# A change to a kernel

A Trainium2 kernel in raw Bass. Each change is traced through the code before it is run; then its result is given, and at the end why.

## The inputs

From the reference program:

~~~python
D_MODEL = 1024
BATCH = 1
SEQ = 1024
DEPTH = 1
DEC_BATCH = 1
DEC_SEQ = 256
PAST_LEN = 128
GRID_W = 64
D_MIX = D_MODEL
NA_HEADS = 8
NA_HEAD_DIM = D_MIX // 2 // NA_HEADS
NA_KH = 8
NA_KW = 16
DIFF_HEADS = 4
DIFF_HALF_DIM = D_MIX // 2 // DIFF_HEADS // 2
DIFF_V_DIM = 2 * DIFF_HALF_DIM
W_NA = NA_HEADS * NA_HEAD_DIM
W_DIFF = DIFF_HEADS * DIFF_V_DIM
D_IN = 3 * W_NA + 3 * W_DIFF
Q_BLOCK = 128
T5_BUCKETS = 32
T5_MAX_DIST = 128
N_EXPERTS = 16
CAPACITY_FACTOR = 2
D_EXPERT = 2816
EPS = 1e-6
kernel_name = 'hymba_na_diff_ec_encoder'
_drawn_inputs = setup_inputs
def setup_inputs(seed: int = 0) -> dict:
    key = jax.random.key(seed)
    ks = jax.random.split(key, 20)
    f32 = jnp.float32
    nrm = lambda k, shape, s: (jax.random.normal(k, shape, f32) * s)
    return {
        'x_prompt': nrm(ks[0], (BATCH, SEQ, D_MODEL), 1.0),
        'x_sample': nrm(ks[1], (DEC_BATCH, DEC_SEQ, D_MODEL), 1.0),
        'mix_norm_w': 1.0 + nrm(ks[2], (DEPTH, D_MODEL), 0.02),
        'w_in': nrm(ks[3], (DEPTH, D_MODEL, D_IN), D_MODEL ** -0.5),
        'na_rpb': nrm(ks[4], (DEPTH, NA_HEADS, 2 * NA_KH - 1, 2 * NA_KW - 1), 0.2),
        'na_norm_w': 1.0 + nrm(ks[5], (DEPTH, NA_HEAD_DIM), 0.02),
        't5_table': nrm(ks[6], (T5_BUCKETS, DIFF_HEADS), 0.2),
        'lambda_q1': nrm(ks[7], (DEPTH, DIFF_HALF_DIM), 0.1),
        'lambda_k1': nrm(ks[8], (DEPTH, DIFF_HALF_DIM), 0.1),
        'lambda_q2': nrm(ks[9], (DEPTH, DIFF_HALF_DIM), 0.1),
        'lambda_k2': nrm(ks[10], (DEPTH, DIFF_HALF_DIM), 0.1),
        'subln_w': 1.0 + nrm(ks[11], (DEPTH, DIFF_V_DIM), 0.02),
        'w_out': nrm(ks[12], (DEPTH, D_MIX, D_MODEL), D_MIX ** -0.5),
        'ffn_norm_w': 1.0 + nrm(ks[13], (DEPTH, D_MODEL), 0.02),
        'w_router': nrm(ks[14], (DEPTH, D_MODEL, N_EXPERTS), D_MODEL ** -0.5),
        'w_gate': nrm(ks[15], (DEPTH, N_EXPERTS, D_MODEL, D_EXPERT), D_MODEL ** -0.5),
        'w_up': nrm(ks[16], (DEPTH, N_EXPERTS, D_MODEL, D_EXPERT), D_MODEL ** -0.5),
        'w_down': nrm(ks[17], (DEPTH, N_EXPERTS, D_EXPERT, D_MODEL), D_EXPERT ** -0.5),
        'final_norm_w': 1.0 + nrm(ks[18], (D_MODEL,), 0.02),
    }
def setup_inputs(seed=0):
    import zlib
    import numpy as np
    out = dict(_drawn_inputs(seed))
    spreads = {}
    factors = {'na_norm_w': 3.61,
     'lambda_k1': 189.248,
     'lambda_q2': 6.619,
     'lambda_k2': 8.0,
     'subln_w': 5.106,
     'ffn_norm_w': 4.322,
     'final_norm_w': 24.401,
     'lambda_q1': 64.0}
    for name, (base, spread) in spreads.items():
        noise = np.random.default_rng([zlib.crc32(name.encode()), seed]).standard_normal(out[name].shape)
        drawn = base * np.exp(spread * noise) if base else spread * noise
        out[name] = __import__('jax').numpy.asarray(drawn.astype(out[name].dtype))
    for name, factor in factors.items():
        out[name] = (out[name] * factor).astype(out[name].dtype)
    return out
~~~

## The kernel

This version passes the check below. Parts that the changes do not touch are left out, as marked.

~~~python
import math
import numpy as np
import concourse.bass as bass
from concourse import mybir
from concourse.alu_op_type import AluOpType as ALU
F32 = mybir.dt.float32
F32R = mybir.dt.float32r
BF16 = mybir.dt.bfloat16
U32 = mybir.dt.uint32
ACT = mybir.ActivationFunctionType
AX_X = mybir.AxisListType.X
P = 128
D = 1024
KT = D // P
NPR, NSA = 1024, 256
T = NPR + NSA
TT = T // P
TPR = NPR // P
# ... lines 19 to 23 left out
NE, FF = 16, 2816
# ... lines 25 to 28 left out
SCALE = 0.125
LAMBDA_INIT = 0.8 - 0.6 * math.exp(0.0)
MASKED = -1e30
BIG = 3e38
# ... lines 33 to 53 left out
def attention_fills():
    n, turn, out = 2 * TT, {}, {}
    for a, b in ((0, NAS), (NAS, STEPS)):
        for s in range(a, b + 2):
            if a <= s - 1 < b:
                turn[s - 1] = n
# ... lines 60 to 63 left out
    return turn, out, n
F_X = 0
F_TURN, F_OUT, F_WO = attention_fills()
# ... lines 67 to 101 left out
FIN_GROUPS = ((7,), (8,), (9,), (0, 1), (2,), (3, 4), (5, 6))
FIN_ORDER = tuple(t for g in FIN_GROUPS for t in g)
SQUARES_AT = {14: (7,), 18: (8,), GU + 1: (9,), NPC - 6: (0, 1, 2), NPC - 5: (3, 4), NPC - 4: (5, 6)}
# ... lines 105 to 112 stand in the diff
    large = 8 + (np.log(np.maximum(n, 1).astype(np.float32) / np.float32(8))
                 / np.float32(math.log(16)) * np.float32(8)).astype(np.int32)
    b = np.where(rel > 0, 16, 0) + np.where(n < 8, n, np.minimum(large, 15))
# ... lines 116 to 119 left out
        self.eng, self.sem, self.n, self.base = eng, sem, 0, 0
# ... lines 121 to 123 left out
    def wait(self):
        self.eng.wait_ge(self.sem, self.base + self.n)
# ... lines 126 to 130 left out
def build(nc, x_prompt, x_sample, mix_norm_w, w_in, na_rpb, na_norm_w, t5_table, lambda_q1,
# ... lines 132 to 156 left out
    K = 1024
    BASE = (nc.sbuf_base + 63) // 64 * 64
    top = [0]
    def at(name, shape, dt, off):
        size = int(np.prod(shape[1:])) * (2 if dt == BF16 else 4)
        top[0] = max(top[0], off + size)
        return nc.alloc_sbuf_tensor_at(name, list(shape), dt, offset=BASE + off)
# ... lines 164 to 211 left out
    identf = after("identf", [P, P], F32)
# ... lines 213 to 217 left out
    rsx = after("rsx", [P, 2 * TT], F32)
    nmax = after("nmax", [P, 2 * TT], F32)
    lsum = after("lsum", [P, 2, TT, 2], F32)
# ... lines 221 to 223 left out
    rl1 = after("rl1", [P, TT], F32)
# ... lines 225 to 236 left out
    h2t = at("h2t", [P, D], F32, 112 * K)
    x2t = at("x2t", [P, D], F32, 116 * K)
    h2T = at("h2T", [P, KT, P], F32, 120 * K)
    fwb = at("fwb", [P, D], F32, 124 * K)
# ... lines 241 to 246 left out
    cutoff = at("cutoff", [NE, 1], F32, 73 * K + 512)
    places = at("places", [P, 2, TT, NE], F32, 74 * K + 512)
    top2 = at("top2", [NE, P], F32, 74 * K)
# ... lines 250 to 256 stand in the diff
    row_le = at("row_le", [P, P], BF16, 78 * K + 128)
    row_lt = at("row_lt", [P, P], BF16, 78 * K + 384)
    less_col = at("less_col", [P, 1], F32, 78 * K + 640)
    g_rest = at("g_rest", [P, TT, NE], F32, 79 * K)
    place[0] = R0
    aff = after("aff", [P, TT, NE], F32)
# ... lines 263 to 278 left out
    X = at("X", [P, KT, 2 * CT], F32R, 85 * K)
# ... lines 280 to 302 left out
    S = nc.alloc_psum_tensor("S", [P, 2, 1024], F32)
    PT = nc.alloc_psum_tensor("PT", [P, 2, 512], F32)
    OG = nc.alloc_psum_tensor("OG", [P, 2, 512], F32)
    O, G = OG[:, 0, :], OG[:, 1, :]
    x_banks = [PT[:, 0, :], PT[:, 1, :], O, G]
# ... lines 308 to 315 left out
    def sem(name):
        return nc.alloc_semaphore(name)
# ... lines 318 to 330 left out
    turned, turned_hi, turned_copied = sem("turned"), sem("turned_hi"), sem("turned_copied")
# ... lines 332 to 343 left out
    exp_done, mixed = sem("exp_done"), sem("mixed")
    y_rest_stored = [sem(f"y_rest_stored{n}") for n in range(3)]
    out_ready, out_read = sem("out_ready"), sem("out_read")
# ... lines 347 to 353 stand in the diff
    aff_ps, cutoff_ps, chosen_ready, pos_ps = sem("aff_ps"), sem("cutoff_ps"), sem("chosen_ready"), sem("pos_ps")
    ng_ready, parts_ready = sem("ng_ready"), sem("parts_ready")
    wrt_in = sem("wrt_in")
# ... lines 357 to 366 left out
    xturned, x_hi, x_split, x_b = sem("xturned"), sem("x_hi"), sem("x_split"), sem("x_b")
# ... lines 368 to 380 left out
    wo_fill = {key: F_WO + 2 * n for n, key in enumerate(wo_order)}
# ... lines 382 to 406 left out
    with nc.Block() as block:
        @block.sync
        def _(sp):
# ... lines 410 to 419 left out
            def x_tile(t):
                if t >= 4:
                    sp.wait_ge(turned, 2 * (t - 3))
# ... lines 423 to 428 left out
            with nc.allow_non_contiguous_dma(reason="128 elements of the T5 table, turned"):
# ... lines 430 to 495 left out
            def x_again(t):
                if t >= 2:
                    sp.wait_ge(x2_ready, t - 1)
                sp.dma_start(xt[:, t % 2, :], octet(xp, xs, t)).then_inc(xt_in[t % 2], 16)
            def mixed_rows(t):
                if t < 2:
                    x_again(t)
                if t >= 2:
                    sp.wait_ge(turned, wo_fill["y", t - 2] + 2)
# ... lines 505 to 517 left out
            sp.dma_start(fwb[:, :], row_of_all(ffn_norm_w[0], D)).then_inc(wrt_in, 16)
            with nc.allow_non_contiguous_dma(reason="rows of 16 of the router"):
                sp.dma_start(wrt[:, :, :], wr.rearrange("(k p) e -> p k e", p=P)).then_inc(wrt_in, 16)
            for t in range(2, TT):
                mixed_rows(t)
            sp.wait_ge(turned, wo_fill["y", TT - 1] + 2)
# ... lines 524 to 550 left out
            sp.wait_ge(h2_stored, 16 * TT)
        @block.tensor
        def _(pe):
            def turn(f, blocks):
                if f >= 2:
                    pe.wait_ge(turned_copied, f - 1)
                for m, src in enumerate(blocks):
                    mm = pe.transpose(PT[0:src.shape[1], f % 2, m * P:(m + 1) * P], src, identf[:, :])
                mm.then_inc(turned, 1)
# ... lines 560 to 596 left out
            def scores(s):
# ... lines 598 to 603 left out
                if s < NAS:
                    kt0, nk = na_window(t)
                    k0, chunks = kt0 * P, [(0, 0, nk)]
                else:
                    k0, nk = df_keys(t)
# ... lines 609 to 625 left out
            def turn_exps(s, fills):
# ... lines 627 to 632 left out
                for n in fills:
                    if blocks[4 * n:4 * n + 4]:
                        turn(F_TURN[s] + n, blocks[4 * n:4 * n + 4])
            def values(s):
                j, t = s // TT, s % TT
                cols = slice(j % JOBS * P, j % JOBS * P + P)
                pe.wait_ge(turned_copied, fill_end(s))
                if s:
                    pe.wait_ge(out_read, s)
                if s < NAS:
                    kt0, nb = na_window(t)[0], na_blocks(t)
                    for b in range(nb):
                        for hf in range(2):
                            mm = pe.matmul(O[64 * hf:64 * hf + 64, 0:P],
                                           V[:, kt0 + b, cols.start + 64 * hf:cols.start + 64 * hf + 64],
                                           PTs[:, hf * nb + b, :], start=(b == 0), stop=(b == nb - 1))
                else:
                    k0, nk = df_keys(t)
                    for b in range(nk // P):
                        mm = pe.matmul(O[:, 0:P], PTs[:, b, :], V[:, k0 // P + b, cols],
                                       start=(b == 0), stop=(b == nk // P - 1))
                mm.then_inc(out_ready, 1)
            def out_turn(s):
                pe.wait_ge(out_read, s + 1)
                turn(F_OUT[s], [oTs[:, :]])
            pe.wait_ge(ident_ready, 1)
            def x_tile_turn(t):
                pe.wait_ge(normed, t + 1)
                for c in range(2):
                    turn(2 * t + c, [xin[t % 4][:, b * P:(b + 1) * P] for b in range(4 * c, 4 * c + 4)])
            x_tile_turn(0)
            for t in range(TT):
# ... lines 665 to 668 left out
                pe.wait_ge(turned_copied, 2 * (t + 1))
# ... lines 670 to 718 left out
            turn_exps(STEPS - 1, (0, 1))
            values(STEPS - 2)
            def y_turn(t):
# ... lines 722 to 727 stand in the diff
                        pe.wait_ge(scores_read, 2 * STEPS)
                    if t >= 2:
                        pe.wait_ge(mixed_read, t - 1)
                    pe.wait_ge(turned_copied, wo_fill["y", t] + 2)
                cols = slice(c * 512, (c + 1) * 512)
# ... lines 733 to 738 stand in the diff
                    mm.then_inc(mixed_ready, 1)
# ... lines 740 to 746 stand in the diff
                for k in range(KT):
# ... lines 748 to 758 stand in the diff
                for m in range(n):
                    pe.matmul(S[:, 0, 512:1024], one[:, :], one[:, :].unsqueeze(1).to_broadcast([P, 4, P]),
                              start=True, stop=True, skip_group_check=True)
            y_turn(0)
# ... lines 763 to 785 stand in the diff
            pe.wait_ge(chosen_ready, 1)
            ranks = S[:, 1, 0:2 * TT * NE].rearrange("p (m t e) -> p m t e", m=2, t=TT)
            def count(out, mat, what, first=False, last=False):
                return pe.matmul(out, mat[:, :], what, start=first, stop=last, skip_group_check=True)
            count(S[:, 1, 0:2 * TT * NE], tri, chosen[:, :, :, :].rearrange("p m t e -> p (m t e)"), first=True)
            for t in range(TPR):
                if t + 1 < TPR:
                    n = TPR - t - 1
                    count(ranks[:, 0, t + 1:TPR, :], one, chosen[:, 0, t, :].unsqueeze(1).to_broadcast([P, n, NE]))
                    count(ranks[:, 1, t + 1:TPR, :], row_le, chosen[:, 1, t, :].unsqueeze(1).to_broadcast([P, n, NE]))
                if t:
                    count(ranks[:, 1, 0:t, :], row_lt, chosen[:, 1, t, :].unsqueeze(1).to_broadcast([P, t, NE]))
                count(ranks[:, 1, 0:TPR, :], one, chosen[:, 0, t, :].unsqueeze(1).to_broadcast([P, TPR, NE]))
            for t in range(TPR, TT):
                if t + 1 < TT:
                    count(ranks[:, :, t + 1:TT, :], one,
                          chosen[:, :, t, :].unsqueeze(2).to_broadcast([P, 2, TT - t - 1, NE]))
                mm = count(ranks[:, 1, TPR:TT, :], one,
                           chosen[:, 0, t, :].unsqueeze(1).to_broadcast([P, TT - TPR, NE]), last=t == TT - 1)
            mm.then_inc(pos_ps, 1)
            def index_list(n):
# ... lines 807 to 809 left out
                for t in range(TPR):
                    pe.matmul(PT[:, 0, 0:PARTS], oh[:, t, :], NG[:, t, job(n - 1), 0:PARTS].rearrange("p a b -> p (a b)"),
                              start=(t == 0), stop=(t == TPR - 1))
                for t in range(2):
                    mm = pe.matmul(PT[:, 0, 8:8 + PARTS], ohs[:, t, :],
# ... lines 815 to 817 left out
            def x_turn(q, b):
                for m in range(2):
                    d = 2 * q + m
                    mm = pe.transpose(x_banks[b][:, m * CP:(m + 1) * CP], xe[:, d * P:(d + 1) * P], identf[:, :])
                if q % 2 == 0:
                    mm = pe.transpose(x_banks[b][:, 2 * CP:2 * CP + 4 * CS], xsm[:, q // 2, :], identf[:, :])
                mm.then_inc(xturned, 1)
            def y_turn(e, q):
                for m in range(2):
                    mm = pe.transpose(PT[:, q % 2, m * P:(m + 1) * P], yTe[:, (2 * q + m) % 4, :], identf[:, :])
                if e == NE - 1:
                    for m in range(2):
                        mm = pe.transpose(PT[0:CS, q % 2, 256 + m * P:256 + (m + 1) * P],
                                          yTs[:, (2 * q + m) % 4, :], identf[:, :])
                elif q % 2:
                    mm = pe.transpose(PT[:, 1, 2 * CP:2 * CP + 4 * CS], yTs[:, :, :].rearrange("p c n -> p (c n)"),
                                      identf[:, :])
                mm.then_inc(yturned, 1)
            stay_busy(8)
            pe.wait_ge(parts_ready, 2)
            index_list(1)
            stay_busy(28)
# ... lines 840 to 847 left out
            def gate_and_up(e, k0):
                for k in (k0, k0 + 1):
                    pe.wait_ge(rounded, e * NPC + k + 1)
                    if k >= 3:
                        pe.wait_ge((gate_added, up_added)[(k - 3) % 2], e * PAIRS + (k - 3) // 2 + 1)
                    elif e:
                        pe.wait_ge(ysum_ready, (e - 1) * KT + 2 * k + 4)
# ... lines 855 to 861 stand in the diff
                    for m in range(2):
                        for kt in range(KT):
                            mm = low(out[:, m, :], wlk[:, kt, m * P:(m + 1) * P], Xb[:, kt, :], kt == KT - 1)
# ... lines 865 to 911 left out
            def next_x_turn(e, q):
                if q < 2:
                    pe.wait_ge(y_copied, 4 * e)
                else:
# ... lines 916 to 923 stand in the diff
                            gate_and_up(e, k - 1)
                    elif k == GU + HALF:
                        down(e, (k, k + 1), (0, 1))
# ... lines 927 to 947 left out
                    if k == GU + HALF + 1:
                        for q in (0, 1):
                            pe.wait_ge(ysum_ready, e * KT + 2 * q + 2)
                            if e + 1 < NE:
                                pe.wait_ge(x_split, 4 * (e + 1) + q + 3)
# ... lines 953 to 960 left out
        def _(act):
            def va_round(w):
                act.wait_ge(va_in[w], 16)
                act.activation(va_h[w][:, :, :], va_st[w][:, :, :], ACT.Copy).then_inc(va_rounded, 1)
            def w_round(n, parts=(0, 1)):
# ... lines 966 to 985 left out
                for m in parts:
                    k = slice(m * KT // 2, (m + 1) * KT // 2)
                    act.activation(dst[:, k, :], w_st[:, k, :], ACT.Copy).then_inc(w_rounded, 1)
            def wo_round(m):
                act.wait_ge(wo_in[m % 3], 16 * (m // 3 + 1))
                act.activation(wo_h[:, 2 * m:2 * m + 2, :], wo_st[m % 3][:, :, :], ACT.Copy).then_inc(wo_rounded, 1)
            def h_round(t):
                for c in range(2):
                    f = F_X + 2 * t + c
                    act.wait_ge(turned, f + 1)
                    act.activation(hT_h[:, 4 * c:4 * c + 4, t * P:(t + 1) * P],
                                   PT[:, f % 2, :].rearrange("p (k n) -> p k n", k=4),
                                   ACT.Copy).then_inc(turned_hi, 1)
# ... lines 999 to 1015 left out
            act.activation(lam_s[:, 2:4], lam_s[:, 0:2], ACT.Exp).then_inc(lam_exp, 1)
            act.wait_ge(F_out, 16)
            def proj_round(j, c):
                i, t0, ln = CHUNK[c]
                act.wait_ge(fill_ready, CHUNKS * j + c + 1)
                act.activation((Kh[j % 2] if i else Qh)[:, t0:t0 + ln], OG[:, 1 if j else c % 2, 0:ln], ACT.Copy,
                               scale=(1.0 if i else SCALE)).then_inc(fill_hi, 1)
# ... lines 1023 to 1030 left out
            def exps(s, hf):
# ... lines 1032 to 1036 left out
                act.activation(e, e, ACT.Exp, scale=-1.0, bias=nmax[:, col:col + 1],
                               accum_out=lsum[:, j % 2, t, hf:hf + 1]).then_inc(exp_done, 1)
            def turned_copy(s):
# ... lines 1040 to 1042 left out
                for n in range(0, nb, 4):
                    m, f = min(4, nb - n), F_TURN[s] + n // 4
                    act.wait_ge(turned, f + 1)
                    act.activation(PTs[:, n:n + m, :], PT[:, f % 2, 0:m * P].rearrange("p (k n) -> p k n", n=P),
                                   ACT.Copy).then_inc(turned_copied, 1)
            def oT_copy(s):
                act.wait_ge(out_ready, s + 1)
                act.activation(oTs[:, :], O[:, 0:P], ACT.Copy).then_inc(out_read, 1)
            def na_out(s):
                f, j, t = F_OUT[s], s // TT, s % TT
                act.wait_ge(turned, f + 1)
                for hf in range(2):
                    act.activation(junk[0][:, 64 * hf:64 * hf + 64], PT[:, f % 2, 64 * hf:64 * hf + 64],
                                   ACT.Square, accum_out=sso[j % 2][:, t, hf:hf + 1])
                act.activation(o_all[j % 2][:, t, :], PT[:, f % 2, 0:P], ACT.Copy).then_inc(turned_copied, 1)
            def df_out(s):
                j, t = s // TT, s % TT
                act.wait_ge(out_ready, s + 1)
                act.activation(junk[1][:, :], O[:, 0:P], ACT.Square, accum_out=sso[j % 2][:, t, 0:1])
                act.activation(o_all[j % 2][:, t, :], O[:, 0:P], ACT.Copy).then_inc(out_read, 1)
# ... lines 1063 to 1116 left out
            def y_round(t):
                for c in range(2):
                    f = wo_fill["y", t] + c
                    act.wait_ge(turned, f + 1)
                    act.activation(yT_h[:, t % 2, 4 * c:4 * c + 4, :],
                                   PT[:, f % 2, :].rearrange("p (k n) -> p k n", k=4),
                                   ACT.Copy).then_inc(turned_hi, 1)
# ... lines 1124 to 1126 left out
            for t in range(TT + 2):
                if 1 <= t <= TT:
                    act.wait_ge(x2_ready, t)
                    if t >= 2:
                        act.wait_ge(ss2_ready, t - 1)
                    act.activation(sq2[:, :], x2t[:, :], ACT.Square,
                                   accum_out=ssx[:, TT + t - 1:TT + t]).then_inc(ss2_ready, 1)
# ... lines 1134 to 1150 stand in the diff
                    act.activation(X[:, 2 * q:2 * q + 4, CP:CT],
                                   x_banks[b][:, 2 * CP:2 * CP + 4 * CS].rearrange("p (k n) -> p k n", k=4), ACT.Copy)
                act.activation(X[:, 2 * q:2 * q + 2, 0:CP],
                               x_banks[b][:, 0:2 * CP].rearrange("p (k n) -> p k n", k=2),
                               ACT.Copy).then_inc(x_hi, 1)
            def p_round(g):
# ... lines 1157 to 1160 left out
                act.activation(piece_conv(wh, g), piece_stage(g), ACT.Copy).then_inc(rounded, 1)
            def y_copy(e, q):
# ... lines 1163 to 1166 left out
                if q % 2:
                    act.activation(ysm[:, q // 2, :], PT[:, 1, 2 * CP:2 * CP + 4 * CS], ACT.Copy,
                                   scale=gate[:, e % 2, 1:2])
                act.activation(ye[:, 256 * q:256 * q + 256], PT[:, q % 2, 0:256], ACT.Copy,
                               scale=gate[:, e % 2, 0:1]).then_inc(y_copied, 1)
# ... lines 1172 to 1177 left out
            def low_copies(e, j):
                if j < GU:
                    act.activation((glo, ulo)[j % 2][:, :, :], gu_slot(e, j)[:, :, CT:2 * CT],
                                   ACT.Copy).then_inc(lows_copied, 1)
                elif j in (GU + HALF - 1, NPC - 1):
                    for c in (0, 2):
                        act.activation(ylo[:, c:c + 2, :], down_banks(e, 4 * (j == NPC - 1) + c)[:, :, CT:2 * CT],
                                       ACT.Copy).then_inc(lows_copied, 2)
# ... lines 1186 to 1190 left out
            for e in range(NE):
                for k in range(NPC):
# ... lines 1193 to 1198 left out
                    if 1 <= k <= GU:
# ... lines 1200 to 1203 left out
                        else:
                            act.wait_ge(hidden_made, n)
                            act.activation(hx[:, j - 1:j + 1, 0:CT], hh[:, :, :], ACT.Copy).then_inc(hidden_hi, 1)
# ... lines 1207 to 1232 left out
            act.activation(xe[:, :], xw[:, :], ACT.Copy, scale=rsx[:, TT:TT + 1]).then_inc(rows_done, 1)
        @block.vector
        def _(dve):
            own = Own(dve, dve_own)
            def t5_table_rows():
                for a, z, b in t5_runs():
                    dve.tensor_copy(t5_p[:, a:z], t5_s[:, b:b + 1].to_broadcast([DF_H, z - a]))
# ... lines 1240 to 1267 left out
            def h_lows(t):
                for c in range(2):
# ... lines 1270 to 1272 left out
                    dve.tensor_tensor(hT_l[out], PT[:, f % 2, :].rearrange("p (k n) -> p k n", k=4),
                                      hT_h[out].bitcast(F32), ALU.subtract).then_inc(turned_copied, 1)
            def window_mask():
# ... lines 1276 to 1295 left out
                dve.tensor_scalar(mask[:, :], msk_w[:, 2, :], -MASKED, MASKED, ALU.mult, ALU.add).then_inc(mask_ready, 1)
# ... lines 1297 to 1301 left out
            for t in range(TT):
                dve.wait_ge(rstd_ready, t + 1)
                dve.scalar_tensor_tensor(xin[t % 4], xin[t % 4], rsx[:, t:t + 1], E[:, 3, :],
                                         ALU.mult, ALU.mult).then_inc(normed, 1)
# ... lines 1306 to 1329 left out
            for n in range(2):
                dve.tensor_tensor_reduce(lam_t[:, n, :], lam_v[:, 2 * n, :], lam_v[:, 2 * n + 1, :], 1.0, 0.0,
                                         ALU.mult, ALU.add, lam_s[:, n:n + 1]).then_inc(lam_sums, 1)
# ... lines 1333 to 1351 left out
            def bias_max(s, hf, src, bias, dst):
                col = 2 * (s % TT) + hf
                dve.tensor_tensor_reduce(dst, src, bias, -1.0, BIG, ALU.add, ALU.min,
                                         nmax[:, col:col + 1]).then_inc(scores_read, 1)
            def na_bias(s):
# ... lines 1357 to 1360 left out
                if s == 0:
                    dve.wait_ge(turned, 2 * TT)
                    dve.wait_ge(squared, TT)
                    dve.wait_ge(W_out, 16 * OC)
                if s >= 2:
                    dve.wait_ge(turned, fill_end(s - 2))
# ... lines 1367 to 1400 left out
            def mix(s):
# ... lines 1402 to 1405 left out
                if s > LAST:
                    dve.wait_ge(turned, fill_end(s - 1))
                own(dve.reciprocal(rl1[:, t:t + 1], lsum[:, j % 2, t, 1:2]))
                own.wait()
                own(dve.tensor_scalar(cf[:, t:t + 1], rl1[:, t:t + 1], lsum[:, j % 2, t, 0:1], lam_s[:, 5:6],
                                      ALU.mult, ALU.mult))
                own.wait()
                dve.scalar_tensor_tensor(a if s < LAST else A[:, 0:nk], E[:, 2 * (s % 2) + 1, 0:nk], cf[:, t:t + 1], a,
                                         ALU.mult, ALU.add).then_inc(mixed, 1)
            def df_bias(s):
# ... lines 1416 to 1422 left out
                if s == NAS:
                    dve.wait_ge(turned_copied, F_OUT[NAS - 1] + 1)
                if s < LAST + 2:
                    dve.wait_ge(turned, fill_end(max(s - 2, NAS - 1)))
# ... lines 1427 to 1458 left out
            def y_lows(t):
                for c in range(2):
                    f = wo_fill["y", t] + c
                    dve.wait_ge(turned_hi, 2 * TT + 2 * t + c + 1)
                    out = (slice(None), t % 2, slice(4 * c, 4 * c + 4), slice(None))
                    dve.tensor_tensor(yT_l[out], PT[:, f % 2, :].rearrange("p (k n) -> p k n", k=4),
                                      yT_h[out].bitcast(F32), ALU.subtract).then_inc(turned_copied, 1)
            def affT_copy(t):
                dve.wait_ge(aff_ps, t + 1)
                row, part = 32 * (t // 2 % 2 if t < TPR else 2), t // 4 if t < TPR else 1
                dve.tensor_copy(WK[row:row + NE, part, t % 2 * P:(t % 2 + 1) * P],
                                O[0:NE, 256:256 + P]).then_inc(affT_ready, 1)
            def best_eight(part, rows, r0, r1):
                for r in range(r0, r1):
                    eight = ranked[0:rows, part, 8 * r:8 * r + 8]
                    own(dve.max(eight, WK[0:rows, part, :]))
                    own.wait()
                    own(dve.match_replace(WK[0:rows, part, :], eight, WK[0:rows, part, :], -1.0))
                    own.wait()
# ... lines 1478 to 1491 left out
                    p, q = q, p
            y_lows(0)
            wo_lows(3)
# ... lines 1495 to 1502 stand in the diff
                    dve.wait_ge(mixed_ready, t)
# ... lines 1504 to 1553 stand in the diff
            merge(1)
            own(dve.tensor_tensor(top2[:, :], merges[:, 2, :], merges[:, 3, ::-1], ALU.max))
            own.wait()
            own(dve.tensor_reduce(cutoff[:, :], top2[:, :], AX_X, ALU.min))
            own.wait()
            dve.tensor_copy(least[0:NE, :], cutoff[:, 0:1].to_broadcast([NE, P])).then_inc(cutoff_ready, 1)
            dve.wait_ge(cutoff_ps, 1)
            for t0, t1, e0 in ((0, TPR, 0), (TPR, TT, 32)):
                lim = S[:, 0, e0:e0 + NE].unsqueeze(1).to_broadcast([P, t1 - t0, NE])
                for m, op in enumerate((ALU.is_gt, ALU.is_equal)):
                    ins = dve.tensor_tensor(chosen[:, m, t0:t1, :], aff[:, t0:t1, :], lim, op)
# ... lines 1565 to 1568 left out
            own(dve.scalar_tensor_tensor(places[:, :, :, :], chosen[:, :, :, :], -10000.0,
                                         S[:, 1, 0:2 * TT * NE].rearrange("p (m t e) -> p m t e", m=2, t=TT),
                                         ALU.mult, ALU.add))
# ... lines 1572 to 1574 left out
            def onehots(n):
# ... lines 1576 to 1578 left out
                dve.tensor_tensor(oh[:, :, :], iotaS[:, :].unsqueeze(1).to_broadcast([P, TPR, P]),
                                   posm[:, 0:TPR, c].to_broadcast([P, TPR, P]), ALU.is_equal)
                for t in range(2):
                    ins = dve.tensor_tensor(ohs[:, t, :].rearrange("p (c n) -> p c n", c=4),
                                            iotaS[:, 0:CS].unsqueeze(1).to_broadcast([P, 4, CS]),
                                            posm[:, TPR + t, c].unsqueeze(1).to_broadcast([P, 4, CS]), ALU.is_equal)
                ins.then_inc(onehot_ready, 1)
            def index_sum(n):
# ... lines 1587 to 1591 left out
                dve.tensor_scalar(idx[:, c, 0:1], PT[:, 0, 0:1], PT[:, 0, 1:2], None, ALU.add).then_inc(idx_first, 1)
                dve.tensor_reduce(gate[:, c, 0:1], PT[:, 0, 2:PARTS], AX_X, ALU.add)
                if n == NE:
                    own(dve.tensor_scalar(token[0:CS, :], PT[0:CS, 0, 8:9], PT[0:CS, 0, 9:10], 1.0 / KT, ALU.add, ALU.mult))
                    own.wait()
                    dve.tensor_scalar(idx_acc[0:CS, :], token[0:CS, :], 0.0, None, ALU.add)
                    dve.tensor_scalar(idx_out[0:CS, :], token[0:CS, :], -float(NPR), None, ALU.add)
                for m in range(2):
                    dve.tensor_scalar(idx[:, c, 1 + m:2 + m], PT[:, 0, 8:9], PT[:, 0, 9:10], chunk[:, m:m + 1],
                                      ALU.add, ALU.add)
                dve.tensor_reduce(gate[:, c, 1:2], PT[:, 0, 10:8 + PARTS], AX_X, ALU.add).then_inc(idx_ready, 1)
# ... lines 1603 to 1606 left out
            def x_lows(n, q, b):
                dve.wait_ge(x_hi, n)
                if q % 2 == 0:
                    dve.tensor_tensor(X[:, 2 * q:2 * q + 4, CT + CP:2 * CT],
                                      x_banks[b][:, 2 * CP:2 * CP + 4 * CS].rearrange("p (k n) -> p k n", k=4),
                                      X[:, 2 * q:2 * q + 4, CP:CT].bitcast(F32), ALU.subtract)
# ... lines 1613 to 1618 stand in the diff
                x_lows(q + 1, q, q)
            for g in range(NCV - 1):
                p_lows(g)
            onehots(2)
            def low_sums(e, j):
                if j < GU:
# ... lines 1625 to 1627 left out
                    if j % 2 == 0:
                        dve.tensor_tensor(gg[:, :, :], hi, lo, ALU.add).then_inc(gate_added, 1)
                    else:
                        dve.tensor_tensor(uu[:, :, :], hi, lo, ALU.add).then_inc(up_added, 1)
# ... lines 1632 to 1635 left out
                        dve.tensor_tensor(hh[:, :, :], sg[:, :, :], uu[:, :, :], ALU.mult).then_inc(hidden_made, 1)
                elif j in (GU + HALF - 1, NPC - 1):
                    for c in (0, 2):
# ... lines 1639 to 1645 left out
                        dve.tensor_tensor(yTe[:, c:c + 2, :], both[:, :, 0:CP], ylo[:, c:c + 2, 0:CP], ALU.add)
                        dve.tensor_tensor(yTs[:, c:c + 2, :], both[:, :, CP:CT], ylo[:, c:c + 2, CP:CT],
                                          ALU.add).then_inc(ysum_ready, 2)
            def fin_norm(t):
# ... lines 1650 to 1653 left out
                dve.scalar_tensor_tensor(fin[t][:, :], fin[t][:, :], rsx[:, t:t + 1], fnb[:, :],
                                         ALU.mult, ALU.mult).then_inc(fin_ready, 1)
            def add_rows(q):
# ... lines 1657 to 1660 left out
                dve.scalar_tensor_tensor(xe[:, cols], PT[:, q % 2, 0:256], gate[:, c, 0:1], xe[:, cols],
                                         ALU.mult, ALU.add)
                dve.scalar_tensor_tensor(xes[:, cols], PT[0:CS, q % 2, 256:512], gate[0:CS, c, 1:2], xes[:, cols],
                                         ALU.mult, ALU.add).then_inc(rows_added, 1)
# ... lines 1665 to 1689 left out
            def sample_squares(c):
                dve.wait_ge(rows_added, 2 * c + 2)
                cols = slice(512 * c, 512 * c + 512)
                dve.tensor_tensor_reduce(sq_s[:, cols], xes[:, cols], xes[:, cols], 1.0, 0.0, ALU.mult, ALU.add,
# ... lines 1694 to 1699 left out
            dve.tensor_tensor(xw[:, :], xe[:, :], fnb[:, :], ALU.mult).then_inc(rows_weighted, 1)
            dve.wait_ge(rows_rstd, 1)
            dve.scalar_tensor_tensor(xes[:, :], xes[:, :], rsx[0:CS, TT + 1:TT + 2], fnb[0:CS, :],
                                     ALU.mult, ALU.mult).then_inc(rows_done_s, 1)
        @block.gpsimd
        def _(pool):
# ... lines 1706 to 1708 left out
            own(pool.memset(identf[:, :], 0.0))
# ... lines 1710 to 1725 left out
            def rstd(col, n, dst_sem):
# ... lines 1727 to 1729 left out
                pool.tensor_tensor(rsx[:, c], rsx[:, c], half[:, 0:1], ALU.pow).then_inc(dst_sem, 1)
# ... lines 1731 to 1749 left out
            pool.wait_ge(turned, 2 * TT)
# ... lines 1751 to 1780 left out
            def heads(j, wide, w, col, t0=0, t1=TT):
                n = (t1 - t0) * P // wide
                ls = lsum[:, j % 2, t0:t1, 0:P // wide]
# ... lines 1784 to 1789 left out
                if wide == NA_D:
                    pool.wait_ge(turned_copied, F_OUT[j * TT + t1 - 1] + 1)
# ... lines 1792 to 1796 left out
                own(pool.tensor_tensor(b, so, a, ALU.mult))
                own.wait()
                own(pool.tensor_tensor(b, b, a, ALU.mult))
                own.wait()
                stand()
                own(pool.tensor_scalar(b, b, 1.0 / wide, EPS, ALU.mult, ALU.add))
# ... lines 1803 to 1805 left out
                own(pool.tensor_tensor(a, a, b, ALU.mult))
                own.wait()
                own(pool.tensor_tensor(y, y, ca[:, 0:n].unsqueeze(2).to_broadcast([P, n, wide]), ALU.mult))
                own.wait()
                own(pool.tensor_tensor(y, y, w[:, :].unsqueeze(1).to_broadcast([P, n, wide]), ALU.mult))
# ... lines 1811 to 1819 left out
            pool.dma_start(bass.AP(Fs_d.tensor, Fs_d.offset, [[NSA + 3 * P + 1, P], [P * (NSA + 3 * P), DF_H], [1, n]]),
                           F_d[:, NPR - NSA:NPR - NSA + n].unsqueeze(0).to_broadcast([P, DF_H, n])).then_inc(Fs_out, 16)
# ... lines 1822 to 1829 left out
            def list_constants():
# ... lines 1831 to 1846 left out
                own(pool.tensor_scalar(less_col[:, :], col_of[:, :], -float(GW // OC), None, ALU.mult))
                own.wait()
                own(pool.tensor_scalar(NG[:, 0:TPR, :, 0], NG[:, 0:TPR, :, 0], col_of[:, 0:1], None, ALU.add))
                own(pool.tensor_scalar(NG[:, 0:TPR, :, 1], NG[:, 0:TPR, :, 1], less_col[:, 0:1], None, ALU.add))
# ... lines 1851 to 1868 left out
            def gate_parts(t0, t1):
                a, rest = aff[:, t0:t1, :], g_rest[:, t0:t1, :]
# ... lines 1871 to 1880 left out
                pool.sem_inc(parts_ready, 1)
            for t in range(TT):
                pool.wait_ge(ss2_ready, t + 1)
# ... lines 1884 to 1889 stand in the diff
                    heads(JOBS8 - 1, DF_V, slw, (JOBS8 - 1) * P, TPR, TT)
                if t == 1:
                    list_constants()
            for t0, t1 in ((0, TPR), (TPR, TT)):
                pool.wait_ge(aff_ready, t1)
                stand()
                gate_parts(t0, t1)
            pool.wait_ge(h2_stored, 16 * TT)
# ... lines 1898 to 1919 left out
            def x_bf16(n, q):
                pool.wait_ge(x_hi, n)
                stand()
                pool.tensor_copy(Xb[:, 2 * q:2 * q + 2, :],
                                 X[:, 2 * q:2 * q + 2, 0:CT].bitcast(F32)).then_inc(x_b, 1)
# ... lines 1925 to 1927 left out
            def scatter(e):
# ... lines 1929 to 1933 left out
                pool.indirect_dma_start(acc_d, bass.IndirectOffsetOnAxis(ap=idx[:, e % 2, 0:1], axis=0), ye[:, :], None,
                                        compute_op=ALU.add).then_inc(scattered, 16)
                for m in range(2):
                    pool.indirect_dma_start(acc_chunks, bass.IndirectOffsetOnAxis(ap=idx[:, e % 2, 1 + m:2 + m], axis=0),
                                            ysm[:, m, :], None, compute_op=ALU.add).then_inc(scattered_s, 16)
            def fin_scale(g):
# ... lines 1940 to 1942 left out
                own(pool.tensor_scalar(rsx[:, c], ssx[:, c], 1.0 / D, EPS, ALU.mult, ALU.add))
                own.wait()
                pool.tensor_tensor(rsx[:, c], rsx[:, c], half[:, 0:len(tiles)], ALU.pow).then_inc(fin_rstd, len(tiles))
# ... lines 1946 to 1969 left out
            own(pool.tensor_tensor(rsx[:, c], ssx[:, c], ssx[:, TT + 2:TT + 4], ALU.add))
            own.wait()
            own(pool.tensor_scalar(rsx[:, c], rsx[:, c], 1.0 / D, EPS, ALU.mult, ALU.add))
            own.wait()
            pool.tensor_tensor(rsx[:, c], rsx[:, c], half[:, 0:2], ALU.pow).then_inc(rows_rstd, 1)
# ... lines 1975 to 2006 left out
~~~

## The check

Each version is built for the chip and then run in the instruction-level simulator with its race detector on. The run must end, and the outputs must be finite and agree with the reference within bounds. A version can fail by a data race, a semaphore race, a deadlock, NaN or inf, wrong values, a read of memory that it has not written, or a refusal by the build. The simulator fills memory that was never written with NaN and refuses most reads of bytes that still belong to an earlier tile.

## Change 1, to the kernel above

~~~diff
--- before.py
+++ after.py
@@ -105,8 +105,8 @@
 NORMS_AT = {GU + 2: (8,), GU + 3: (9,), NPC - 6: (0, 1), NPC - 5: (2,), NPC - 4: (3, 4), NPC - 3: (5, 6)}
 LOWS_FIRST = (GU + 1, GU + 3, GU + 5, GU + HALF + 2, GU + HALF + 4)
 PARTS = 5
-ROUNDS_AHEAD = {6: (0, 5, 6), 7: (0, 11, 12), 10: (1, 5, 6)}
-ROUNDS_BEHIND = {5: (0, 0, 5), 6: (0, 6, 11), 7: (0, 12, 16), 9: (1, 0, 5), 10: (1, 6, 11), 11: (1, 11, 12)}
+ROUNDS_AHEAD = {6: (0, 5, 6), 7: (0, 11, 12), 10: (1, 8, 9), 11: (1, 9, 11)}
+ROUNDS_BEHIND = {5: (0, 0, 5), 6: (0, 6, 11), 7: (0, 12, 16), 9: (1, 0, 8), 11: (1, 11, 12)}
 def t5_runs():
     rel = np.arange(-(NPR - 1), NPR)
     n = np.abs(rel)
@@ -250,7 +250,7 @@
     wrt = at("wrt", [P, KT, NE], F32, 76 * K)
     lg = at("lg", [P, 2, NE], F32, 76 * K + 512)
     eg = at("eg", [P, 2, NE], F32, 76 * K + 640)
-    zer = at("zer", [P, NE], F32, 76 * K + 768)
+    fwc = at("fwc", [P, KT], F32, 76 * K + 832)
     chosen = at("chosen", [P, 2, TT, NE], BF16, 77 * K)
     tri = at("tri", [P, P], BF16, 77 * K + 640)
     one = at("one", [P, P], BF16, 77 * K + 896)
@@ -347,7 +347,7 @@
     y_stored = sem("y_stored")
     y_in, xt_in = [sem("y_in0"), sem("y_in1")], [sem("xt_in0"), sem("xt_in1")]
     x2_ready, h2_ready, x2_stored, h2_stored = sem("x2_ready"), sem("h2_ready"), sem("x2_stored"), sem("h2_stored")
-    ss2_ready, rs2_ready = sem("ss2_ready"), sem("rs2_ready")
+    ss2_ready, rs2_ready, h2_scaled, wr_scaled = sem("ss2_ready"), sem("rs2_ready"), sem("h2_scaled"), sem("wr_scaled")
     logits_ready, logits_neg, logits_exp = sem("logits_ready"), sem("logits_neg"), sem("logits_exp")
     aff_ready, affT_ready = sem("aff_ready"), sem("affT_ready")
     cutoff_ready = sem("cutoff_ready")
@@ -722,6 +722,11 @@
                 pe.wait_ge(y_in[t % 2], 16 * (t // 2 + 1))
                 for c in range(2):
                     turn(wo_fill["y", t] + c, [yt[t % 2][:, b * P:(b + 1) * P] for b in range(4 * c, 4 * c + 4)])
+            def aff_turn(t):
+                pe.wait_ge(aff_ready, t + 1)
+                if t >= 1:
+                    pe.wait_ge(affT_ready, t)
+                pe.transpose(O[0:NE, 256:256 + P], aff[:, t, :], identf[:, :]).then_inc(aff_ps, 1)
             def wo_half(t, c):
                 if c == 0:
                     if t == 0:
@@ -733,6 +738,8 @@
                 for k in range(KT):
                     if t == 0 and c == 0 and k % 2 == 0:
                         pe.wait_ge(wo_split, k // 2 + 1)
+                    if t >= 2 and c == 0 and k == KT // 2:
+                        aff_turn(t - 2)
                     mm = three(S[:, t % 2, cols], yT_h[:, t % 2, k, :], yT_l[:, t % 2, k, :],
                                wo_h[:, k, cols], wo_l[:, k, cols], k == 0, k == KT - 1)
                 if c == 1:
@@ -740,7 +747,7 @@
             def router(t):
                 pe.wait_ge(turned_copied, wo_fill["h", t] + 2)
                 if t == 0:
-                    pe.wait_ge(wrt_in, 32)
+                    pe.wait_ge(wr_scaled, 1)
                     pe.wait_ge(out_read, STEPS)
                 else:
                     pe.wait_ge(logits_neg, t)
@@ -748,11 +755,6 @@
                     mm = pe.matmul(G[:, 0:NE], h2T[:, k, :], wrt[:, k, :],
                                    start=(k == 0), stop=(k == KT - 1))
                 mm.then_inc(logits_ready, 1)
-            def aff_turn(t):
-                pe.wait_ge(aff_ready, t + 1)
-                if t >= 1:
-                    pe.wait_ge(affT_ready, t)
-                pe.transpose(O[0:NE, 256:256 + P], aff[:, t, :], identf[:, :]).then_inc(aff_ps, 1)
             def stay_busy(n):
                 pe.wait_ge(ng_ready, 1)
                 pe.wait_ge(mixed_read, TT - 1)
@@ -763,23 +765,23 @@
             values(STEPS - 1)
             for t in range(TT + 2):
                 if t == TT:
-                    stay_busy(28)
+                    stay_busy(6)
                 if t == TT + 1:
                     stay_busy(6)
                 if t < TT:
                     wo_half(t, 0)
                 if 1 <= t <= TT:
-                    pe.wait_ge(h2_ready, t)
+                    pe.wait_ge(x2_ready, t)
                     for c in range(2):
-                        turn(wo_fill["h", t - 1] + c, [h2t[:, b * P:(b + 1) * P] for b in range(4 * c, 4 * c + 4)])
+                        turn(wo_fill["h", t - 1] + c, [x2t[:, b * P:(b + 1) * P] for b in range(4 * c, 4 * c + 4)])
                 if t + 1 < TT:
                     y_turn(t + 1)
-                if t >= 2:
-                    aff_turn(t - 2)
                 if t < TT:
                     wo_half(t, 1)
                 if 1 <= t <= TT:
                     router(t - 1)
+                if t >= TT:
+                    aff_turn(t - 2)
             stay_busy(36)
             pe.wait_ge(cutoff_ready, 1)
             pe.transpose(S[:, 0, 0:48], least[:, :], identf[0:48, 0:48]).then_inc(cutoff_ps, 1)
@@ -855,7 +857,11 @@
                     whk, out = piece_conv(wh, e * NPC + k), gu_slot(e, k)
                     for m in range(2):
                         for kt in range(KT):
+                            if e == k == m == 0 and kt % 2 == 0:
+                                pe.wait_ge(x_split, kt // 2 + 1)
                             high(out[:, m, :], whk[:, kt, m * P:(m + 1) * P], X[:, kt, :], kt == 0)
+                if e == k0 == 0:
+                    pe.wait_ge(x_b, 4)
                 for k in (k0, k0 + 1):
                     pe.wait_ge(split, e * NPC + k + 1)
                     wlk, out = piece_conv(wl, e * NPC + k), gu_slot(e, k)
@@ -916,8 +922,9 @@
                     pe.wait_ge(x_split, 4 * (e + 1) + q - 1)
                 x_turn(q, q % 2)
             for e in range(NE):
-                pe.wait_ge(x_split, 4 * (e + 1))
-                pe.wait_ge(x_b, 4 * (e + 1))
+                if e:
+                    pe.wait_ge(x_split, 4 * (e + 1))
+                    pe.wait_ge(x_b, 4 * (e + 1))
                 for k in range(NPC):
                     if k < GU:
                         if k % 2:
@@ -1134,17 +1141,18 @@
                 if t >= 2:
                     u = t - 2
                     act.wait_ge(logits_neg, u + 1)
-                    act.activation(eg[:, u % 2, :], lg[:, u % 2, :], ACT.Exp, scale=-1.0,
+                    act.activation(eg[:, u % 2, :], lg[:, u % 2, :], ACT.Exp,
                                    bias=nmax[:, u:u + 1], accum_out=lsum[:, 0, u, 0:1]).then_inc(logits_exp, 1)
                 if t + 1 < TT:
                     y_round(t + 1)
-                if t == TT:
-                    act.wait_ge(logits_ready, TT - 1)
-                    for c in range(2):
-                        f = wo_fill["h", TT - 1] + c
-                        act.wait_ge(turned, f + 1)
-                        act.activation(h2T[:, 4 * c:4 * c + 4, :], PT[:, f % 2, :].rearrange("p (k n) -> p k n", k=4),
-                                       ACT.Copy).then_inc(turned_copied, 1)
+                if 1 <= t <= TT:
+                    act.wait_ge(rs2_ready, t)
+                    if t == 1:
+                        act.wait_ge(wr_scaled, 1)
+                    if t >= 2:
+                        act.wait_ge(h2_stored, 16 * (t - 1))
+                    act.activation(h2t[:, :], x2t[:, :], ACT.Copy,
+                                   scale=rsx[:, TT + t - 1:TT + t]).then_inc(h2_scaled, 1)
             def x_round(n, q, b):
                 act.wait_ge(xturned, n)
                 if q % 2 == 0:
@@ -1495,8 +1503,32 @@
             dve.wait_ge(wo_split, 3)
             own(dve.memset(WK[:, :, :], 0.0))
             own(dve.memset(least[:, :], 0.0))
-            own(dve.memset(zer[:, :], 0.0))
             own.wait()
+            def turned_x2(u):
+                for c in range(2):
+                    f = wo_fill["h", u] + c
+                    dve.wait_ge(turned, f + 1)
+                    if u >= 1 and c == 0:
+                        dve.wait_ge(logits_ready, u)
+                    dve.tensor_copy(h2T[:, 4 * c:4 * c + 4, :],
+                                    PT[:, f % 2, :].rearrange("p (k n) -> p k n", k=4)).then_inc(turned_copied, 1)
+            def logits_of(v):
+                dve.wait_ge(logits_ready, v + 1)
+                dve.wait_ge(rs2_ready, v + 1)
+                own(dve.tensor_tensor_reduce(lg[:, v % 2, :], G[:, 0:NE], rsx[:, TT + v:TT + v + 1].to_broadcast([P, NE]),
+                                             1.0, -BIG, ALU.mult, ALU.max, nmax[:, v:v + 1]))
+                own.wait()
+                dve.tensor_scalar(nmax[:, v:v + 1], nmax[:, v:v + 1], -1.0, None, ALU.mult).then_inc(logits_neg, 1)
+            def affinities(v):
+                dve.wait_ge(logits_exp, v + 1)
+                own(dve.reciprocal(rl1[:, v:v + 1], lsum[:, 0, v, 0:1]))
+                own.wait()
+                dve.tensor_scalar(aff[:, v, :], eg[:, v % 2, :], rl1[:, v:v + 1], None,
+                                  ALU.mult).then_inc(aff_ready, 1)
+            def rounds_of(table, t):
+                if t in table:
+                    dve.wait_ge(affT_ready, 4 if t < 8 else TPR)
+                    best_eight(table[t][0], 48, *table[t][1:])
             for t in range(TT + 2):
                 u = t - 1
                 if 1 <= t <= TT:
@@ -1504,50 +1536,42 @@
                     dve.wait_ge(xt_in[u % 2], 16 * (u // 2 + 1))
                     if u >= 1:
                         dve.wait_ge(x2_stored, 16 * u)
-                        dve.wait_ge(h2_ready, u)
+                        dve.wait_ge(h2_scaled, u)
+                        dve.wait_ge(turned, wo_fill["h", u - 1] + 2)
                     own(dve.tensor_tensor(x2t[:, :], S[:, u % 2, :], xt[:, u % 2, :], ALU.add))
                     own.wait()
                     dve.sem_inc(mixed_read, 1)
                     dve.sem_inc(x2_ready, 1)
+                if t == 1:
+                    dve.wait_ge(wrt_in, 32)
+                    own(dve.tensor_tensor(h2t[:, :].rearrange("p (k n) -> p k n", k=KT),
+                                          fwb[:, :].rearrange("p (k n) -> p k n", k=KT),
+                                          identf[:, :].unsqueeze(1).to_broadcast([P, KT, P]), ALU.mult))
+                    own.wait()
+                    own(dve.tensor_reduce(fwc[:, :], h2t[:, :].rearrange("p (k n) -> p k n", k=KT), AX_X, ALU.add))
+                    own.wait()
+                    dve.tensor_tensor(wrt[:, :, :], wrt[:, :, :], fwc[:, :].unsqueeze(2).to_broadcast([P, KT, NE]),
+                                      ALU.mult).then_inc(wr_scaled, 1)
                 if t >= 2:
-                    v = t - 2
-                    dve.wait_ge(logits_ready, v + 1)
-                    dve.tensor_tensor_reduce(lg[:, v % 2, :], G[:, 0:NE], zer[:, :],
-                                             -1.0, BIG, ALU.add, ALU.min, nmax[:, v:v + 1]).then_inc(logits_neg, 1)
-                    dve.wait_ge(logits_exp, v + 1)
-                    own(dve.reciprocal(rl1[:, v:v + 1], lsum[:, 0, v, 0:1]))
-                    own.wait()
-                    dve.tensor_scalar(aff[:, v, :], eg[:, v % 2, :], rl1[:, v:v + 1], None,
-                                      ALU.mult).then_inc(aff_ready, 1)
-                if t in ROUNDS_AHEAD:
-                    best_eight(ROUNDS_AHEAD[t][0], 48, *ROUNDS_AHEAD[t][1:])
-                if 1 <= t <= TT:
-                    dve.wait_ge(rs2_ready, t)
-                    if u == 0:
-                        dve.wait_ge(wrt_in, 32)
-                    if u >= 1:
-                        dve.wait_ge(turned, wo_fill["h", u - 1] + 2)
-                        dve.wait_ge(h2_stored, 16 * u)
-                    dve.scalar_tensor_tensor(h2t[:, :], x2t[:, :], rsx[:, TT + u:TT + u + 1], fwb[:, :],
-                                             ALU.mult, ALU.mult).then_inc(h2_ready, 1)
-                    for c in range(2 if u < TT - 1 else 0):
-                        f = wo_fill["h", u] + c
-                        dve.wait_ge(turned, f + 1)
-                        if u >= 1 and c == 0:
-                            dve.wait_ge(logits_ready, u)
-                        dve.tensor_copy(h2T[:, 4 * c:4 * c + 4, :],
-                                        PT[:, f % 2, :].rearrange("p (k n) -> p k n", k=4)).then_inc(turned_copied, 1)
+                    logits_of(t - 2)
+                if t == TT + 1:
+                    affT_copy(TT - 2)
+                if t == TT:
+                    turned_x2(TT - 1)
+                if t >= 2:
+                    affinities(t - 2)
+                rounds_of(ROUNDS_AHEAD, t)
+                if 2 <= t < TT:
+                    affT_copy(t - 2)
+                if 1 <= t < TT:
+                    turned_x2(u)
                 if t + 1 < TT:
                     y_lows(t + 1)
-                if 2 <= t < TT:
-                    affT_copy(t - 2)
-                if t in ROUNDS_BEHIND:
-                    dve.wait_ge(affT_ready, 4 if t < 8 else TPR)
-                    best_eight(ROUNDS_BEHIND[t][0], 48, *ROUNDS_BEHIND[t][1:])
+                if t == TT + 1:
+                    affT_copy(TT - 1)
+                rounds_of(ROUNDS_BEHIND, t)
                 if t == 8:
                     merge(0)
-                if t >= TT:
-                    affT_copy(t - 2)
             dve.wait_ge(affT_ready, TT)
             best_eight(1, 80, 12, 16)
             dve.tensor_copy(least[32:48, :], ranked[64:80, 1, P - 1:P].to_broadcast([NE, P]))
@@ -1613,6 +1637,7 @@
                 dve.tensor_tensor(X[:, 2 * q:2 * q + 2, CT:CT + CP],
                                   x_banks[b][:, 0:2 * CP].rearrange("p (k n) -> p k n", k=2),
                                   X[:, 2 * q:2 * q + 2, 0:CP].bitcast(F32), ALU.subtract).then_inc(x_split, 1)
+            dve.wait_ge(h2_ready, TT)
             onehots(1)
             index_sum(1)
             for q in range(4):
@@ -1884,6 +1909,10 @@
                 rstd(TT + t, D, rs2_ready)
                 pool.wait_ge(x2_ready, t + 1)
                 pool.dma_start(octet_of(acc_d, t), x2t[:, :]).then_inc(x2_stored, 16)
+                pool.wait_ge(h2_scaled, t + 1)
+                if t == 0:
+                    pool.wait_ge(wrt_in, 32)
+                pool.tensor_tensor(h2t[:, :], h2t[:, :], fwb[:, :], ALU.mult).then_inc(h2_ready, 1)
                 pool.wait_ge(h2_ready, t + 1)
                 pool.dma_start(octet_of(hn_d, t), h2t[:, :]).then_inc(h2_stored, 16)
                 if t == 0:
~~~

### Trace

1. Hunks in order.
- `ROUNDS_AHEAD`/`ROUNDS_BEHIND`: which top-eight rounds run at which trip.
- SBUF: `zer` (76K+768, 64 B) goes; `fwc` [P,8] F32 appears at 76K+832.
- Semaphores `h2_scaled`, `wr_scaled`.
- PE: `aff_turn` moves into `wo_half` at k=4 (bank O); the router waits `wr_scaled`; `x2t` is turned instead of `h2t`; shorter `stay_busy`.
- PE experts: the `x_split`/`x_b` waits of e=0 move into `gate_and_up`.
- ACT: Exp loses `scale=-1.0`; the last `h2T` copy goes; a Copy `x2t`→`h2t` scaled by `rsx` comes.
- DVE: helpers, the `wrt` scaling at t=1, a reordered loop, and `h2_ready` awaited before `onehots(1)`.
- Pool: `h2t` times `fwb`, then `h2_ready`.

2. Rounds. Part 0 is 0–5 (t=5), 5–6, 6–11 (t=6), 11–12, 12–16 (t=7). Part 1 is now 0–8 (behind 9), 8–9 (ahead 10), 9–11 (ahead 11), 11–12 (behind 11), then the printed `best_eight(1, 80, 12, 16)`. No gap or repeat. Is the data there? Behind t=5 follows `affT_copy(3)`, so `affT_ready` is 4. Behind t=9 follows `affT_copy(7)`, so it is 8. At t=11 `affT_copy(8)` writes rows 64–79, and the 48-row rounds do not touch them. The last call follows `dve.wait_ge(affT_ready, TT)`. This closes.

3. Space. `wrt` takes 76K to +512, `lg` to +640, `eg` to +768; `fwc` takes +832 to +864; `chosen` starts at 77K (+1024). `places` ends at 75K+768. No printed overlap. An earlier owner of these 32 bytes is not printed; the bytes up to +832 were cleared by the old memset before the loop, and the new write is later, at t=1. No evidence of a fault.

4. Algebra. `fwb[p,d]` is w[d]. Multiplying by `identf` broadcast over k and summing n gives `fwc[p,k]`=w[128k+p], which matches `wrt` loaded as "(k p) e -> p k e". So G = x2·(w·wr), and `logits_of` multiplies it by rstd of the same token: the old logits up to rounding. The reduce is now mult, max, from -BIG: `nmax` is the maximum, then negated in place after `own.wait()`. Exp takes lg + nmax with scale one. The old form stored -G and used scale -1. Signs agree. One PSUM operand (G) and one SBUF broadcast operand are legal; the Trainium skill on PSUM allows at most one PSUM tensor input for a VectorE instruction.

5. Scratch use of `h2t` at t=1. DVE writes it after `wrt_in` 32 and `mixed_ready` 1, reads it in the reduce after `own.wait()`, and only then signals `wr_scaled`. ACT's first `h2t` write waits `wr_scaled`, so that is ordered. Could an earlier owner of 112K be alive, now that `rs2_ready` is not awaited first? `mixed_ready` 1 implies that all attention matmuls and the tile 0 y load are done, and `x2t` beside it is written at the same point. The 112K layout before is not printed.

6. `h2t` chain. ACT t: `rs2_ready` t, `h2_stored` 16(t-1), Copy, `h2_scaled`. Pool: `h2_scaled` t+1, `wrt_in` 32 on the first trip, multiply, `h2_ready`, wait, DMA, `h2_stored`. For t=10 ACT waits 144, the store of tile 8. ACT makes 10 increments, and Pool waits up to 10. Every pair of accesses is ordered.

7. `x2t` overwrite at DVE t (u=t-1). Readers of the old tile: ACT Square, ACT Copy (`h2_scaled` u), Pool's DMA (`x2_stored` 16u), PE turns (`turned` h(u-1)+2). Square is covered because that Copy waited `rs2_ready` u, which Pool raises after `ss2_ready` u. All four are covered.

8. Deadlock, trip t=2.
- PE `wo_half(2,0)` stops at k=4 for `aff_ready` 1.
- DVE t=2 needs `mixed_ready` 2 (PE t=1), `h2_scaled` 1 (ACT t=1, through Pool `rs2_ready` 1), then `logits_ready` 1 (PE router(0), end of t=1). It raises `logits_neg` 1.
- ACT t=2 runs Square and then Exp, before `y_round(3)`; `logits_exp` 1 lets DVE raise `aff_ready` 1.
- PE goes on, raising `aff_ps` 1; DVE does `affT_copy(0)`, then `turned_x2(1)`, needing the h1 turns, for which PE waits `x2_ready` 2, already raised.
- PE y3 turn needs `turned_copied` of the earlier fill, given by `turned_x2(1)`. ACT `y_round(3)` and DVE `y_lows(3)` follow.

No cycle. Trip 1 ends ACT with the Copy waiting `wr_scaled`, which DVE raises before `turned_x2(0)`; no cycle there either.

9. Last trips.
- t=10: PE `stay_busy` needs `mixed_read` 9 (DVE t=9). The h9 turns need `x2_ready` 10. DVE does `logits_of(8)`, `turned_x2(9)` (`logits_ready` 9, met at PE t=9), `affinities(8)`. PE router(9) has `logits_neg` 9 and the copies; `aff_turn(8)` has `aff_ready` 9, `affT_ready` 8.
- t=11: DVE `logits_of(9)`, `affT_copy(8)`, `affinities(9)`. PE `aff_turn(9)` needs `affT_ready` 9 and `aff_ready` 10, both before DVE's `affT_copy(9)`.

Had `affT_copy(8)` come after the second rounds, only delay would follow. Closes.

10. Banks. `aff_turn` writes O amid an S accumulation; O, G and S are separate banks, so its flags cannot clear S's bits. First use at t=2 follows router(0)'s `out_read` STEPS. DVE's read of O is closed by `affT_ready`. G is rewritten only after `logits_neg`, signalled after the read by `own.wait()`. PT fills keep the h-before-y order on DVE, so the `turned_copied` counts keep their meaning, the last h fill included.

11. Double buffers. `eg[u%2]` is rewritten by Exp after `logits_neg` u+1. Is `affinities(u-2)` complete by then? DVE passed `affT_copy(u-2)`, which waited `aff_ps`, itself after `aff_ready`. For u=9 that copy was `affT_copy(7)` at t=9. `lg` reuse is covered by `logits_exp`.

12. Experts. `X[:, kt, :]` for kt=0,1 needs `x_split` 1; kt=2,3 needs 2, their sample columns written at q=0 in `2*q:2*q+4`; kt=4 needs 3, kt=6 needs 4. The code waits kt//2+1. `Xb` is read only by `low`, after `x_b` 4. For e≥1 the old waits remain. Could the first `high` hit a bank that `x_lows` still reads (O or G for q=2,3)? `gu_slot` is not printed. Only k=0, m=0 runs before `x_split` 4, so the exposure is one bank. S is not in `x_banks`, and DVE's reads of S precede `onehots(1)`.

13. Region reuse after the loop. `fwb` is now read last by Pool, no longer by DVE. DVE's later writes are guarded by the new `dve.wait_ge(h2_ready, TT)`. The removed ACT wait on the last h turn had also ordered ACT after DVE's `fwb` read. Whether SP's weight loads or ACT's `p_round` land on 112K–128K before a wait is in omitted lines; nothing printed shows an unordered write.

14. Weighing. No printed fault on values, counts or cycles. The riskiest new access is Pool's in-place `h2t` multiply with its late `fwb` read, closed for DVE by `dve.wait_ge(h2_ready, TT)`; next is the early first `high`, closed for X by `pe.wait_ge(x_split, kt // 2 + 1)`. What remains is a race through unprinted overlays or banks. Forecast: it passes.

Verdict before the run: it passes the check (chance of passing: 79 in 100).

### Result

The version passed the check.

## Why change 1 passed

A near version failed with a data race:

~~~text
RaceCondition: Single-core race (core 0)
WRITE(ohs_185) without proper synchronization with prior op READ(fwb_132) which is Pool instruction #251, but this WRITE is only synchronized with Pool instructions through #249.
Prior Instruction I-36465 :  PL TensorTensor wait:S[h2_scaled]>=10 out=[dt.float32@h2t_129_set:[[1024, 128], [1, 1024]]] in=[dt.float32@h2t_129_set:[[1024, 128], [1, 1024]], dt.float32@fwb_132_set:[[1024, 128], [1, 1024]]] op=AluOpType.mult  update:S[h2_ready]++1
[cut]
~~~

From that version to this one:

~~~diff
--- before.py
+++ after.py
@@ -1638,4 +1638,5 @@
                                   x_banks[b][:, 0:2 * CP].rearrange("p (k n) -> p k n", k=2),
                                   X[:, 2 * q:2 * q + 2, 0:CP].bitcast(F32), ALU.subtract).then_inc(x_split, 1)
+            dve.wait_ge(h2_ready, TT)
             onehots(1)
             index_sum(1)
~~~

The weakest place is the last read of `fwb`. The change gives it to Pool: `pool.tensor_tensor(h2t[:, :], h2t[:, :], fwb[:, :], ALU.mult).then_inc(h2_ready, 1)`. DVE later writes `ohs` in `onehots(1)`. The message pairs that write with the `fwb` read; the offset of `ohs` is not printed, so the overlap is known from the message.

Before the change DVE itself made the last `fwb` read, and PE's h turns waited `h2_ready`, so the following logits reached DVE only after it. Now PE turns `x2t` after `x2_ready`, and neither the logits nor the affinities of a tile depend on Pool's multiply for that tile. DVE could reach `onehots(1)` while the multiply for tile 9 still reads.

The near version's message shows this: the prior read waits `h2_scaled` for 10, so it is the tenth and last multiply, Pool instruction #251, and the write was ordered only through #249. The sole difference is `dve.wait_ge(h2_ready, TT)`. Ten multiplies add one each, so the value 10 means that the last has completed.

The deciding rule is in the Trainium skill's architecture page, and the message applies it: engines run in parallel and are ordered only through semaphores. Whether the near version would corrupt values on a chip is not run.

The trace in hindsight. The forecast was right. Step 13 decided it: it saw that "`fwb` is now read last by Pool" and closed DVE's later writes with the new wait; the near run confirms that this wait is needed. No step about the code as printed is false. The aside in step 9, that with `affT_copy(8)` "after the second rounds, only delay would follow", is false if those are `rounds_of(ROUNDS_BEHIND, t)` at t=11: `affT_copy(9)` stands before that call and waits `aff_ps` 10, while PE's `aff_turn(9)` waits `affT_ready` 9, which only `affT_copy(8)` can supply, so the result would be a deadlock. Recounted: 10 `h2_ready` increments meet TT = 10, and the `h2_stored` wait at t=10 is 16·9 = 144. Steps 3, 5, 12 and 13 rested on left-out lines: earlier owners of 76K+832 and 112K, `gu_slot`, and later writers of 112K–128K. The pass settles those doubts for the simulator only.

To carry over. When a change moves the last read of a buffer to another engine, find every later write to the same bytes and check that a wait reaches that read's own completion, since the old chain of semaphores may no longer pass through it.
